# A change to a kernel

A Trainium2 kernel in raw Bass. Each change is traced through the code before it is run; then its result is given, and at the end why.

## The inputs

From the reference program:

~~~python
D_MODEL = 1024
BATCH = 1
SEQ = 128
DEPTH = 2
DEC_BATCH = 1
DEC_SEQ = 256
PAST_LEN = 128
GRID_W = 64
N_EVEN = (DEPTH + 1) // 2
N_ODD = DEPTH // 2
RMS_EPS = 1e-6
NEG_INF = -1e30
SSD_INNER = D_MODEL
SSD_HEADDIM = 64
SSD_HEADS = SSD_INNER // SSD_HEADDIM
SSD_GROUPS = 2
SSD_STATE = 128
SSD_CONV = 5
SSD_CHUNK = 128
SSD_XBC = SSD_INNER + 2 * SSD_GROUPS * SSD_STATE
HY_CH = D_MODEL
HY_ORDER = 2
HY_SHORT = 3
HY_BANDS = 16
HY_FEAT = 1 + 2 * HY_BANDS
HY_HID = 64
HY_MIN_DECAY = abs(math.log(1e-2) / 1.5)
HY_MAX_DECAY = abs(math.log(1e-2) / 0.3)
EVEN_IN = SSD_INNER + SSD_XBC + SSD_HEADS + 3 * HY_CH
EVEN_OUT = SSD_INNER + HY_CH
HEAD_DIM = 64
NA_HEADS = D_MODEL // 128
NA_WIDTH = NA_HEADS * HEAD_DIM
NA_WIN_R = 8
NA_WIN_C = 16
NA_QCB = 16
NA_KCB = NA_QCB + NA_WIN_C
MLA_HEADS = D_MODEL // 128
MLA_Q_RANK = D_MODEL // 4
MLA_KV_RANK = D_MODEL // 8
MLA_NOPE = 64
MLA_ROPE = 32
MLA_V = 64
MLA_QK = MLA_NOPE + MLA_ROPE
ROPE_FREQS = MLA_ROPE // 4
MOE_GROUPS = 4
~~~

The reference program's inputs, by name, type and shape:

~~~text
x_prompt: float32 [1, 128, 1024]
x_sample: float32 [1, 256, 1024]
state_ssd: float32 [1, 1, 2, 16, 64, 128]
cache_na_k: float32 [1, 1, 8, 128, 64]
cache_na_v: float32 [1, 1, 8, 128, 64]
cache_mla_ckv: float32 [1, 1, 128, 128]
cache_mla_krope: float32 [1, 1, 128, 32]
c: float32 [1, 1024]
c_ctx: float32 [1024]
w_ada: float32 [2, 1024, 6144]
b_ada: float32 [2, 6144]
norm_mix: float32 [2, 1024]
norm_ffn: float32 [2, 1024]
norm_final: float32 [1024]
ev_w_in: float32 [1, 1024, 5648]
ev_conv_w: float32 [1, 5, 1536]
ev_conv_b: float32 [1, 1536]
ssd_A_log: float32 [1, 2, 16]
ssd_dt_bias: float32 [1, 2, 16]
ssd_d: float32 [1, 16]
ssd_norm: float32 [1, 1024]
hy_conv_w: float32 [1, 3, 3072]
hy_conv_b: float32 [1, 3072]
hy_w1: float32 [1, 33, 64]
hy_b1: float32 [1, 64]
hy_w2: float32 [1, 64, 64]
hy_b2: float32 [1, 64]
hy_w3: float32 [1, 64, 4096]
hy_freq: float32 [1, 2, 64]
hy_bias: float32 [1, 2, 1024]
ev_w_out: float32 [1, 2048, 1024]
od_w_in: float32 [1, 1024, 1952]
mla_q_norm: float32 [1, 256]
mla_w_uq: float32 [1, 256, 768]
mla_kv_norm: float32 [1, 128]
mla_w_ukv: float32 [1, 128, 1024]
na_rel_bias: float32 [1, 8, 15, 31]
od_w_out: float32 [1, 1024, 1024]
moe_w_gr: float32 [2, 1024, 4]
moe_b_gr: float32 [2, 4]
moe_w_er: float32 [2, 1024, 32]
moe_b_er: float32 [2, 32]
moe_w_gate: float32 [2, 32, 1024, 256]
moe_w_up: float32 [2, 32, 1024, 256]
moe_w_down: float32 [2, 32, 256, 1024]
~~~

## The kernel

This version passes the check below. Parts that the changes do not touch are left out, as marked.

~~~python
from contextlib import ExitStack
import math
import numpy as np
import concourse.bass as bass
from concourse import mybir
F32 = mybir.dt.float32
I32 = mybir.dt.int32
BF16 = mybir.dt.bfloat16
ALU = mybir.AluOpType
ACT = mybir.ActivationFunctionType
AX_X = mybir.AxisListType.X
P = 128
D = 1024
KD = D // P
LP, LS = 128, 256
T = LP + LS
NT = T // P
SEGS = ((0, LP), (LP, T))
EPS = 1e-6
HEADS, HDIM, STATE, GROUPS = 16, 64, 128, 2
# ... lines 21 to 24 left out
HY_TAPS, HY_HID, HY_FEAT, HY_BANDS = 3, 64, 33, 16
COL_XBC, COL_DT, COL_HY = D, D + XBC, D + XBC + HEADS
AH, AD = 8, 64
GRID_W, WIN_R, WIN_C = 64, 8, 16
ROPE = 32
QK = AD + ROPE
QR = 256
E, PERG, NG, HID = 32, 8, 4, 256
CAP = 64
PAIRS = E // 2
ROUNDS = T // CAP
BIG = 1e30
SLOT, NSLOT = 4096, 6
ADA_AFTER = {("z", 3): (0, 4), ("z", 7): (0, 6), ("xbc", 3): (0, 8), ("xbc", 7): (0, 10), ("xbc", 11): (1, 0),
             ("hy", 0, 3): (1, 2), ("hy", 0, 7): (1, 4), ("hy", 1, 3): (1, 6), ("hy", 1, 7): (1, 8), ("hy", 2, 3): (1, 10)}
def stream_plan():
    first = [("ada", 0, b) for b in range(4)]
    for kind in [("z",)] * 2 + [("xbc",)] * 3 + [("hy", q) for q in range(3) for _ in range(2)]:
        block = kind + (sum(x[:-1] == kind for x in first),)
        first.append(block)
        l, b = ADA_AFTER.get(kind + (4 * block[-1] + 3,), (0, None))
# ... lines 46 to 64 stand in the diff
        for i in range(2):
            job(("ada", l, b + i), "dve", ("ada", l, b + i))
# ... lines 67 to 139 left out
    def moe(l):
        job(("ss", "ffn%d" % l), "act")
        job(("rt", l), "dve")
        for t in range(NT):
            for h in range(2):
                job(("htk", l, t, h), "act")
        job(("pos", l), "dve")
        job(("tbl", l), "dve")
        job(("MOE", l), "none")
        for k in range(KD):
# ... lines 150 to 174 stand in the diff
        job(("qm", h), "act")
# ... lines 176 to 182 stand in the diff
    job(("ss", "final"), "act")
    for t in range(NT):
        for h in range(2):
# ... lines 186 to 197 stand in the diff
        [("b_ada", 96)], [("hy_conv_w", 72)], [("ev_conv_w", 60)]]
PAR = {}
for i, tile in enumerate(ROWS):
    at = 0
# ... lines 202 to 207 left out
C_ID, C_GT, C_LE, C_LT, C_GE, C_ONE = (i * P for i in range(6))
NCST = 6 * P
def host_constants():
# ... lines 211 to 214 left out
    rev = (8 * (row + col == P - 1)).astype(np.float32)
# ... lines 216 to 230 left out
    feats = np.concatenate([feat(LP), feat(LS)], 1).astype(np.float32)
    deltas = np.linspace(abs(math.log(1e-2) / 1.5), abs(math.log(1e-2) / 0.3), D)
    t = np.concatenate([times(LP), times(LS)])
    decay = np.exp(-t[:, None] * deltas).astype(np.float32).reshape(NT, P, D)
# ... lines 235 to 241 stand in the diff
    ang = pos[:, None, :] * inv[None, :, None]
    rope = np.stack([np.stack([np.cos(ang), np.cos(ang)], 1), np.stack([-np.sin(ang), np.sin(ang)], 1)])
    rope = rope.reshape(2, ROPE, LS).transpose(1, 0, 2).astype(np.float32)
    slots = np.tile(np.arange(T), (P, 1)).astype(np.float32)
    small = np.concatenate([np.tile(np.arange(E) * CAP, (P, 1)), np.tile(np.arange(ROUNDS) * CAP, (P, 1)),
                            i[:, None] + 1, np.tile(np.arange(NT) * P, (P, 1)), np.tile(8 - np.arange(8), (P, 1)),
# ... lines 248 to 251 left out
def build_kernel(nc, A, K, outs):
    with ExitStack() as ctx:
        sems = {}
        def S(name):
            if name not in sems:
                sems[name] = ctx.enter_context(nc.semaphore(name))
            return sems[name]
        def sb(name, shape, dt=F32):
            return ctx.enter_context(nc.sbuf_tensor(name, shape, dt))
        ring = sb("ring", [P, NSLOT * SLOT])
        xT = sb("xT", [P, KD, T])
        hT = sb("hT", [P, KD, T])
# ... lines 264 to 269 left out
        scr = sb("scr", [P, 656])
        small = sb("small", [P, E + ROUNDS + 1 + NT + PERG + 4])
        sgn, pick, eps = small[:, -4:-3], small[:, -3:-1], small[:, -1:]
# ... lines 273 to 279 stand in the diff
        after, upto = cst[:, C_GT:C_GT + P], cst[:, C_LE:C_LE + P]
        before, since = cst[:, C_LT:C_LT + P], cst[:, C_GE:C_GE + P]
        ones = cst[:, C_ONE:C_ONE + P]
        def area(at, *shape):
            n = int(np.prod(shape))
            assert at + n <= 19712, (at, shape)
            v = ar[:, at:at + n]
            if len(shape) == 2:
                v = v.rearrange("p (a b) -> p a b", a=shape[0])
            if len(shape) == 3:
                v = v.rearrange("p (a b c) -> p a b c", a=shape[0], b=shape[1])
            return v
        prow = area(16000, 4, P)
# ... lines 293 to 299 stand in the diff
        btok = area(10752, NT, 2 * STATE)
# ... lines 301 to 338 left out
        fpar = area(14912, 4)
# ... lines 340 to 372 stand in the diff
        xsT = area(2048, 2, D)
# ... lines 374 to 394 left out
        def sq_base(which):
            return sum(n for i, (w, n) in enumerate(SQ_N) if i < [x for x, _ in SQ_N].index(which))
        MODS = ["mix0", "ffn0", "mix1", "ffn1", "final"]
        done = S("pe_done")
        taken = {"act": S("act_took"), "dve": S("dve_took")}
        def full(eng, *name):
            eng.wait_ge(done, JOB[name] + 1)
        def took(eng, *name):
            i = JOB[name]
            if TAKER[i] == "none" and name[0] == "U":
                i += 1
# ... lines 406 to 412 stand in the diff
            def __call__(self, ins):
# ... lines 414 to 436 left out
        def block_view(b):
            s = slot(LOAD_AT[b])
            if b == ("od", 3):
                return s[:, 0:8 * 416].rearrange("p (k n) -> p k n", k=8)
            return s.rearrange("p (k n) -> p k n", k=16 if b[0] == "wout" else 8)
# ... lines 442 to 448 left out
        block = ctx.enter_context(nc.Block())
        @block.sync
        def _(sp):
            for t in range(NT):
                src = A["x_prompt"][0] if t == 0 else A["x_sample"][0, (t - 1) * P:t * P, :]
                sp.dma_start(xrow[:, t, :], src).then_inc(S("x_in"), 16)
            def static_load(k, first_after_experts):
                s = k % NSLOT
                if k >= NSLOT and not first_after_experts:
                    sp.wait_ge(done, LAST_USE[LOADS[k - NSLOT]] + 1)
                sp.dma_start(block_view(LOADS[k]), block_source(LOADS[k])).then_inc(S("full%d" % s), 16)
            def pair_loads(l, n, b, first):
                for part, name in enumerate(("moe_w_gate", "moe_w_up", "moe_w_down")):
                    s = expert_slot(b, part)
                    if first:
# ... lines 464 to 469 stand in the diff
                        sp.wait_ge(S("gu_done%d" % l) if part < 2 else S("down_done%d" % l), n - 1)
                    pair = n % PAIRS
                    src = A[name][l].rearrange("(q e) (p k) n -> q p e (k n)", e=2, p=P)
                    src = src[pair] if isinstance(pair, int) else src[bass.ds(pair, 1)].rearrange("q p e m -> (q p) e m")
                    dst = ring[:, s * SLOT:(s + 1) * SLOT].rearrange("p (e m) -> p e m", e=2)
# ... lines 475 to 499 left out
        def _(pe):
            state = {"i": 0}
            def open_bank(*name):
# ... lines 503 to 511 stand in the diff
                n = in_.shape[0]
                return nc.tensor.transpose(out, in_, ident[0:n, 0:n])
            def arrived(b):
                k = LOAD_AT[b]
                pe.wait_ge(S("full%d" % (k % NSLOT)), 16 * (k // NSLOT + 1))
            def project(name, w, col, rhs, width=T, m=P, k0=KD):
                ps = open_bank(*name)
                for k in range(k0):
                    last = mm(ps[0:m, 0:width], w[:, k, col:col + m], rhs[:, k, 0:width], k == 0, k == k0 - 1)
                last.then_inc(done, 1)
# ... lines 522 to 541 left out
            def sum_squares(which, src, n):
                ps = open_bank("ss", which)
                for k in range(n):
                    pe.wait_ge(S("sq"), sq_base(which) + k + 1)
                    last = mm(ps[:, 0:T], ones, src[:, k, :], k == 0, k == n - 1)
                last.then_inc(done, 1)
# ... lines 548 to 739 left out
            def moe(l):
# ... lines 741 to 764 left out
                for c in range(2):
                    pe.wait_ge(S("onehot"), 2 * l + c + 1)
                    for r in range(ROUNDS):
                        for par_ in range(2):
                            for t in range(NT):
                                at = 2 * PAIRS * (c * ROUNDS + r)
# ... lines 771 to 773 left out
                    if c == 0:
# ... lines 775 to 782 stand in the diff
                     ("x_ps", "x_act", "x_dve", "gu_done", "hid", "ht_done", "ht_act", "down_done", "d_act", "d_dve")}
# ... lines 784 to 848 left out
                for k in range(KD):
                    ps = open_bank("yTr", l, k)
                    pe.wait_ge(S("yc"), NT * (l + 1))
                    for t in range(NT):
                        last = tr(ps[:, t * P:(t + 1) * P], yc[:, t, k * P:(k + 1) * P])
                    last.then_inc(done, 1)
# ... lines 855 to 931 stand in the diff
            tr(ps[:, 0:P], ckctok)
            tr(ps[0:QK, P:2 * P], kr96).then_inc(done, 1)
# ... lines 934 to 940 left out
            for h in range(AH):
# ... lines 942 to 945 left out
                ps = open_bank("km", h)
                mm(ps[0:AD, :], wukv[:, h * 2 * AD:h * 2 * AD + AD], ckvT, True, True).then_inc(done, 1)
            for t in range(4):
# ... lines 949 to 968 stand in the diff
                project(("odout", m), block_view(("odout", m // 4)), m % 4 * P, oT)
            moe(1)
            sum_squares("final", area(sq_at["final"], KD, T), KD)
# ... lines 972 to 979 left out
        def _(act):
# ... lines 981 to 998 left out
            def root(which, width):
                full(act, "ss", which)
                A_(rstd, bank("ss", which)[:, 0:T], ACT.Sqrt, bias=eps[:, 0:1], scale=1.0 / width).then_inc(taken["act"], 1)
            def squares(which, src, n, *product):
                dst = area(sq_at[which], n, T)
                for k in range(n):
                    if product:
                        took(act, *product, k)
                    A_(dst[:, k, :], src[:, k, :], ACT.Square).then_inc(S("sq"), 1)
# ... lines 1008 to 1184 left out
            moe(0)
            squares("mix1", xT, KD, "yTr", 0)
# ... lines 1187 to 1241 stand in the diff
                last = A_(kmT[AD:QK, h, T:T + P], bank("mctx")[AD:QK, P:2 * P], ACT.Copy)
            last.then_inc(taken["act"], 1)
            full(act, "ckvtok")
            A_(ckto, bank("ckvtok")[:, 0:P], ACT.Copy)
            A_(krto, bank("ckvtok")[:, P:P + QK], ACT.Copy).then_inc(taken["act"], 1)
# ... lines 1247 to 1249 left out
            for h in range(AH):
                full(act, "qm", h)
                A_(qmT[0:QK, h, :], bank("qm", h)[0:QK, 0:T], ACT.Copy).then_inc(taken["act"], 1)
                full(act, "km", h)
                A_(kmT[0:AD, h, :], bank("km", h)[0:AD, :], ACT.Copy).then_inc(taken["act"], 1)
# ... lines 1255 to 1261 stand in the diff
            for t in range(NT):
                for h in range(2):
                    full(act, "out", t, h)
                    A_(fino[:, t, h * 512:(h + 1) * 512], bank("out", t, h)[:, :], ACT.Copy).then_inc(taken["act"], 1)
                took(act, "out", t, 1)
                dst = outs[0][0] if t == 0 else outs[1][0, (t - 1) * P:t * P, :]
# ... lines 1268 to 1271 left out
        def _(dve):
            TT, TS, STT = nc.vector.tensor_tensor, nc.vector.tensor_scalar, nc.vector.scalar_tensor_tensor
# ... lines 1274 to 1278 left out
            def take(ins):
                ins.then_inc(taken["dve"], 1)
# ... lines 1281 to 1500 left out
            def moe(l):
# ... lines 1502 to 1610 left out
                for t in range(NT):
                    dve.wait_ge(S("yg%d" % t), 16 * (l + 1))
                    link(TS(yc[:, t, :], yg[t][:, 0, :], ysw[:, t:t + 1], None, mult))
# ... lines 1614 to 1662 stand in the diff
            for k in range(2):
                STT(out=latT[:, k, :], in0=latT[:, k, :], scalar=col("mla_q_norm", k), in1=rstd, op0=mult, op1=mult).then_inc(S("qn"), 1)
            took(dve, "ss", "kv")
# ... lines 1666 to 1671 stand in the diff
                last = nc.vector.stream_shuffle(qrv[:, h, :], qr[:, h, :], SWAP)
            link(last)
# ... lines 1674 to 1680 stand in the diff
            link(nc.vector.reciprocal(rstd, rstd))
            for k in range(KD):
                STT(out=hT[:, k, :], in0=xT[:, k, :], scalar=col("norm_final", k), in1=rstd, op0=mult, op1=mult).then_inc(S("fin"), 1)
        @block.gpsimd
        def _(pool):
            dma = pool.dma_start
# ... lines 1687 to 1718 left out
            for which, (block, b) in enumerate(((LOADS[len(FIRST) - 6], 0), (LOADS[len(FIRST) - 5], 1))):
# ... lines 1720 to 1725 left out
                else:
                    for o in range(2):
                        dma(hyb[:, :, o, :], A["hy_bias"][0, o].rearrange("(b n) -> b n", b=2).partition_broadcast(P))\
# ... lines 1729 to 1735 stand in the diff
                dma(wr[:, :, NG:NG + E], A["moe_w_er"][l].rearrange("(k p) n -> p k n", p=P)).then_inc(sem, 16)
                dma(rbias[:, 0:NG], A["moe_b_gr"][l].partition_broadcast(P)).then_inc(sem, 16)
                dma(rbias[:, NG:NG + E], A["moe_b_er"][l].partition_broadcast(P)).then_inc(sem, 16)
                dma(slotrow, K["k_slots"]).then_inc(sem, 16)
                sq = area(sq_at["ffn%d" % l], KD, T)
# ... lines 1741 to 1744 left out
                    nc.gpsimd.tensor_tensor(sq[:, 0, :], sq[:, 0, :], sq[:, k, :], ALU.add).then_inc(S("sqsum"), 1)
# ... lines 1746 to 1784 left out
                src = outs_d[l].rearrange("(c t p) n -> t p c n", c=2, p=P)
                for t in range(NT):
                    dma(yg[t], src[t]).then_inc(S("yg%d" % t), 16)
            moe(0)
            full(pool, "yTr", 0, KD - 1)
            dma(kctok.rearrange("p (h c) -> p h c", h=AH), A["cache_na_k"][0, 0].rearrange("h t c -> t h c")).then_inc(S("nactx_in"), 16)
            dma(vctok.rearrange("p (h c) -> p h c", h=AH), A["cache_na_v"][0, 0].rearrange("h t c -> t h c")).then_inc(S("nactx_in"), 16)
# ... lines 1792 to 1815 stand in the diff
        'ssd_dt_bias', 'ssd_d', 'ssd_norm', 'hy_conv_w', 'hy_conv_b', 'hy_w1', 'hy_b1', 'hy_w2', 'hy_b2', 'hy_w3',
        'hy_freq', 'hy_bias', 'ev_w_out', 'od_w_in', 'mla_q_norm', 'mla_w_uq', 'mla_kv_norm', 'mla_w_ukv',
# ... lines 1818 to 1820 left out
def kernel(**inputs):
# ... lines 1822 to 1826 left out
    arrays, given, consts, outs = {}, {}, {}, []
    for name in _INS:
        a = _np.ascontiguousarray(inputs[name])
        arrays[f"in_{name}_dram"] = a
        given[name] = nc.dram_tensor(f"in_{name}_dram", a.shape, _mybir.dt.from_np(a.dtype), kind="ExternalInput").ap()
    for name, a in host_constants().items():
        a = _np.ascontiguousarray(a)
        arrays[f"in_{name}_dram"] = a
        consts[name] = nc.dram_tensor(f"in_{name}_dram", a.shape, _mybir.dt.from_np(a.dtype), kind="ExternalInput").ap()
# ... lines 1836 to 1840 left out
~~~

## The check

Each version is built for the chip and then run in the instruction-level simulator with its race detector on. The run must end, and the outputs must be finite and agree with the reference within bounds. A version can fail by a data race, a semaphore race, a deadlock, NaN or inf, wrong values, a read of memory that it has not written, or a refusal by the build. The simulator fills memory that was never written with NaN and refuses most reads of bytes that still belong to an earlier tile. The race detector takes semaphore waits and drains, with what follows from them, as order. Queue order serves between TensorE's matmuls and transposes, except in the row-tile case below; on another engine it does not order a compute instruction's write after an earlier compute instruction's read, whatever the distance. It also counts as data races, when nothing orders them, two engines on one PSUM bank and 32-partition quadrant, reads included; two matmuls from different row tiles of one tiling mode into one bank and quadrant; and two Pool instructions in which different Q7 cores both read or both write the same 16 partitions, the cores being counted from each operand's start partition. A wait on an engine's compute instruction covers its earlier compute instructions. Most reads of SBUF or PSUM bytes last written under another tensor's name are refused, padding included.

## Change 1, to the kernel above

~~~diff
--- before.py
+++ after.py
@@ -46,19 +46,19 @@
         if b is not None:
             first += [("ada", l, b), ("ada", l, b + 1)]
     first += [("wout", b) for b in range(4)]
-    second = [("od", b) for b in range(4)] + [("odout", b) for b in range(2)]
+    second = [("od", b) for b in (3, 0, 1, 2)] + [("odout", b) for b in range(2)]
     return first, second
 FIRST, SECOND = stream_plan()
 LOADS = FIRST + SECOND
 LOAD_AT = {n: k for k, n in enumerate(LOADS)}
 HY_SLOTS = [k % NSLOT for k in (len(FIRST) - 6, len(FIRST) - 5)]
 assert len(FIRST) % NSLOT == 3 and len(SECOND) % NSLOT == 0 and 3 * PAIRS % NSLOT == 0
-TURNS = [(i, h) for h in range(AH) for i in ("p", 0, 1)]
+TURNS = [(kind, i, g) for kind in ("na", "ml") for g in range(AH // 2) for i in ("p", 0, 1)]
 QUADS = [(t, q) for t in range(NT) for q in range(4)]
 def bank_plan():
     j = []
-    def job(name, by, block=None):
-        j.append((name, by, block))
+    def job(name, by, block=None, bank=None):
+        j.append((name, by, block, bank))
     def ada(l, b):
         for i in range(2):
             job(("adaw", l, b + i), "act")
@@ -150,25 +150,13 @@
             job(("yTr", l, k), "dve")
     moe(0)
     job(("ss", "mix1"), "act")
+    for c in range(4):
+        job(("lat", c), "act", ("od", 3) if c == 3 else None)
     for c in range(8):
         job(("qk", c), "act", ("od", c // 4) if c % 4 == 3 else None)
-    for t in range(NT):
-        job(("v", t), "act", ("od", 2) if t == 2 else None)
-    for c in range(4):
-        job(("lat", c), "act", ("od", 3) if c == 3 else None)
-    job(("ktok",), "act")
-    job(("kctx",), "act")
-    def heads(kind):
-        for n in range(-2, len(TURNS) + 1):
-            if n + 2 < len(TURNS):
-                job((kind,) + TURNS[n + 2], "dve")
-            if 0 <= n < len(TURNS):
-                job((kind + "t",) + TURNS[n], "act")
-            if n >= 1:
-                job((kind + "o",) + TURNS[n - 1], "act")
-    heads("na")
-    job(("ss", "q"), "act")
-    job(("ss", "kv"), "act")
+        if c == 2:
+            job(("ss", "q"), "act")
+            job(("ss", "kv"), "act")
     job(("mctx",), "act")
     job(("ckvtok",), "act")
     for h in range(AH):
@@ -176,7 +164,19 @@
         job(("km", h), "act")
     for t in range(4):
         job(("vm", t), "act")
-    heads("ml")
+    for t in range(NT):
+        job(("v", t), "act", ("od", 2) if t == 2 else None)
+    job(("ktok",), "act")
+    job(("kctx",), "act")
+    for n in range(-2, len(TURNS) + 1):
+        if n + 2 < len(TURNS):
+            for a in range(2):
+                job(("score", n + 2, a), "act", None, (n + 2) % 2 * 2 + a)
+        if 0 <= n < len(TURNS):
+            job(("turned", n, 0), "act", None, 4)
+            job(("turned", n, 1), "dve", None, 5)
+        if n >= 1:
+            job(("mixed", n - 1), "act", None, 6 + (n - 1) % 2)
     for m in range(KD):
         job(("odout", m), "dve", ("odout", m // 4) if m % 4 == 3 else None)
     moe(1)
@@ -186,12 +186,24 @@
             job(("out", t, h), "act")
     return j
 PLAN = bank_plan()
-JOB = {n: i for i, (n, _, _) in enumerate(PLAN)}
+JOB = {n: i for i, (n, _, _, _) in enumerate(PLAN)}
 assert len(JOB) == len(PLAN)
-TAKER = [by for _, by, _ in PLAN]
+TAKER = [by for _, by, _, _ in PLAN]
 RANK = [TAKER[:i].count(TAKER[i]) + 1 for i in range(len(PLAN))]
-LAST_USE = {b: i for i, (_, _, b) in enumerate(PLAN) if b is not None}
+LAST_USE = {b: i for i, (_, _, b, _) in enumerate(PLAN) if b is not None}
 assert set(LAST_USE) == set(LOADS)
+def bank_order():
+    at, held, banks, prior = 7, {}, [], []
+    for i, (_, _, _, bank) in enumerate(PLAN):
+        if bank is None:
+            bank = at = (at + 1) % 8
+        banks.append(bank)
+        prior.append(held.get(bank))
+        held[bank] = i
+    return banks, prior
+BANK, PRIOR = bank_order()
+LAST_SCORES_NA = ("score", len(TURNS) // 2 - 1, 1)
+LAST_MIXED = ("mixed", len(TURNS) - 1)
 HY_LOADS = 8
 ROWS = [[("c_ctx", 8), ("c", 8), ("norm_mix", 16), ("norm_ffn", 16), ("norm_final", 8), ("ssd_norm", 8),
          ("mla_q_norm", 2), ("mla_kv_norm", 1), ("ev_conv_b", 12), ("hy_conv_b", 24)],
@@ -235,7 +247,7 @@
     q = np.arange(LS) % GRID_W
     c0 = np.clip(q - WIN_C // 2, 0, GRID_W - WIN_C)
     ok = (q[None, :] >= c0[:, None]) & (q[None, :] < c0[:, None] + WIN_C)
-    mask = np.where(ok, 0.0, -8.0 * BIG).astype(np.float32).reshape(2, P, LS)
+    mask = np.where(ok, 0.0, -BIG).astype(np.float32).reshape(2, P, LS)[:, ::-1]
     nf = ROPE // 4
     inv = 10000.0 ** (-np.arange(nf) / nf)
     pos = np.stack([np.arange(LS) // GRID_W, np.arange(LS) % GRID_W])
@@ -273,7 +285,8 @@
         cond = par[:, 2 * P + NROWS[2]:2 * P + NROWS[2] + 2 * KD + 30]
         counti = sb("counti", [P, 1], I32)
         ar = sb("arena", [P, 19712])
-        banks = [ctx.enter_context(nc.psum_tensor("bank%d" % i, [P, 512], F32)) for i in range(8)]
+        psum = ctx.enter_context(nc.psum_tensor("bank", [P, 8, 512], F32))
+        banks = [psum[:, i, :] for i in range(8)]
         rows_d = [nc.dram_tensor("rows%d" % l, (T, D), F32).ap() for l in range(2)]
         outs_d = [nc.dram_tensor("expert_rows%d" % l, (2 * T, D), F32).ap() for l in range(2)]
         ident = cst[:, C_ID:C_ID + P]
@@ -293,7 +306,7 @@
         d2 = area(16512, 2)
         d8 = area(16514, P)
         xrow = area(8192, NT, D)
-        sq_at = {"mix0": 3072, "ssd": 6144, "ffn0": 6144, "mix1": 0, "q": 15872, "kv": 16640, "ffn1": 0, "final": 0}
+        sq_at = {"mix0": 3072, "ssd": 6144, "ffn0": 6144, "mix1": 0, "ffn1": 0, "final": 0}
         szT = area(0, KD, T)
         xbcT = area(3072, KX, T)
         xtok = area(7680, NT, D)
@@ -340,33 +353,36 @@
         farg = area(14916, T)
         fk = area(15300, T)
         h1 = area(15684, T)
-        qkT = area(0, 8, T)
-        vtok = area(3072, NT, 512)
-        kcT = area(4608, 4, P)
-        kctok, vctok = area(5120, 512), area(5632, 512)
+        qT = area(0, 4, T)
+        kT = area(1536, 4, 4 * P)
+        vtok = area(3584, NT, 512)
+        vctok = area(5120, 512)
+        kctok = area(5632, 512)
         ktok = area(6144, 512)
-        ncsc = [area(at, T) for at in (7168, 7552, 9728)]
-        npt = area(7936, 2, T)
-        nbias = area(8704, 2, LS)
-        nmask = area(9216, 2, LS)
-        rope = area(10752, 2, LS)
-        latT = area(11264, 4, T)
-        wuq = area(12800, 2, AH * QK)
-        wukv = area(14336, AH * 2 * AD)
-        ckvT = area(15360, 4 * P)
-        vm = area(15872, 4, 512)
-        sqq = area(sq_at["q"], 2, T)
-        rkv = area(17920, T)
-        ckto = area(18304, P)
-        krto = area(18432, QK)
-        ckctok = area(18528, P)
-        kr96 = area(18656, QK)
-        nrows = area(18752, 3, 4)
-        krot = area(18768, LS)
-        rev = area(19024, P)
-        qmT = area(0, AH, T)
-        kmT = area(3072, AH, 512)
-        qrot = area(8704, AH * LS)
+        latT = area(6656, 4, T)
+        rope = area(8192, 2, LS)
+        ckvT = area(8704, 4 * P)
+        qmT = area(9216, AH, T)
+        kmT = area(12288, AH, 4 * P)
+        vm = area(16384, 4, 512)
+        ckto = area(18432, P)
+        krto = area(18560, QK)
+        ckctok = area(18656, P)
+        kr96 = area(18784, QK)
+        nrows = area(18880, 3, 4, 2)
+        krot = area(18904, LS)
+        rev = area(19160, P)
+        nmask = scr[:, 0:512].rearrange("p (i n) -> p i n", i=2)
+        mla = ring[:, 3 * SLOT:4 * SLOT]
+        wuq = mla[:, 0:1536].rearrange("p (k n) -> p k n", k=2)
+        wukv = mla[:, 1536:2560]
+        sqq = mla[:, 2560:3328].rearrange("p (k n) -> p k n", k=2)
+        sqkv, rkv = mla[:, 3328:3712], mla[:, 3712:4096]
+        nbias = ring[:, 4 * SLOT:5 * SLOT].rearrange("p (i h n) -> p i h n", i=2, h=AH)
+        heads_at = ring[:, 5 * SLOT:6 * SLOT]
+        prob = [heads_at[:, 768 * b:768 * b + 768].rearrange("p (a n) -> p a n", a=2) for b in range(3)]
+        probT = [heads_at[:, 2304 + 768 * b:3072 + 768 * b].rearrange("p (a n) -> p a n", a=2) for b in range(2)]
+        qrot = heads_at[:, 0:AH * LS]
         oT = hT
         fino = area(4096, NT, D)
         xs = area(0, 2, D)
@@ -406,7 +422,7 @@
             if TAKER[i] != "none":
                 eng.wait_ge(taken[TAKER[i]], RANK[i])
         def bank(*name):
-            return banks[JOB[name] % 8]
+            return banks[BANK[JOB[name]]]
         class Chain:
             def __init__(self, eng, name):
                 self.eng, self.sem, self.n = eng, S(name), 0
@@ -464,6 +480,8 @@
                         last = max(k for k in range(len(FIRST) if l == 0 else len(LOADS)) if k % NSLOT == s)
                         if l == 0 and s in HY_SLOTS:
                             sp.wait_ge(done, JOB[("inv", 1, 1, 1, 3)] + 1)
+                        elif l == 1 and s >= 3:
+                            sp.wait_ge(done, JOB[(("vm", 3), LAST_SCORES_NA, LAST_MIXED)[s - 3]] + 1)
                         else:
                             sp.wait_ge(done, LAST_USE[LOADS[last]] + 1)
                     else:
@@ -503,9 +521,9 @@
                 i = state["i"]
                 assert PLAN[i][0] == name, (PLAN[i][0], name)
                 state["i"] += 1
-                if i >= 8:
-                    took(pe, *PLAN[i - 8][0])
-                return banks[i % 8]
+                if PRIOR[i] is not None:
+                    took(pe, *PLAN[PRIOR[i]][0])
+                return banks[BANK[i]]
             def mm(out, lhsT, rhs, start, stop_):
                 return nc.tensor.matmul(out, lhsT, rhs, start=start, stop=stop_, skip_group_check=True)
             def tr(out, in_):
@@ -775,8 +793,9 @@
                         last.then_inc(S("tbl0"), 1)
                 last.then_inc(done, 1)
                 assert PLAN[state["i"]][0] == ("MOE", l)
-                for j in range(state["i"] - 8, state["i"]):
-                    took(pe, *PLAN[j][0])
+                held = {BANK[j]: PLAN[j][0] for j in range(state["i"])}
+                for b in range(8):
+                    took(pe, *held[b])
                 state["i"] += 1
                 r = trips(pe, l)
                 s = {x: S("%s%d" % (x, l)) for x in
@@ -855,77 +874,19 @@
             moe(0)
             sum_squares("mix1", area(sq_at["mix1"], KD, T), KD)
             mixer_input(2)
+            arrived(("od", 3))
+            for c in range(3):
+                project(("lat", c), block_view(("od", 3)), c * P, hT)
+            project(("lat", 3), block_view(("od", 3)), QR + P - AD, hT, m=QK)
             for c in range(8):
                 if c % 4 == 0:
                     arrived(("od", c // 4))
                 project(("qk", c), block_view(("od", c // 4)), c % 4 * P, hT)
-            arrived(("od", 2))
-            for t in range(NT):
-                ps = open_bank("v", t)
-                w = block_view(("od", 2))
-                for k in range(KD):
-                    last = mm(ps[:, :], hT[:, k, t * P:(t + 1) * P], w[:, k, :], k == 0, k == KD - 1)
-                last.then_inc(done, 1)
-            arrived(("od", 3))
-            for c in range(3):
-                project(("lat", c), block_view(("od", 3)), c * P, hT)
-            project(("lat", 3), block_view(("od", 3)), QR + P - AD, hT, m=QK)
-            ps = open_bank("ktok")
-            took(pe, "lat", 3)
-            for c in range(4):
-                last = tr(ps[:, c * P:(c + 1) * P], qkT[:, 4 + c, 0:P])
-            last.then_inc(done, 1)
-            ps = open_bank("kctx")
-            pe.wait_ge(S("nactx_in"), 16 * 5)
-            for c in range(4):
-                last = tr(ps[:, c * P:(c + 1) * P], kctok[:, c * P:(c + 1) * P])
-            last.then_inc(done, 1)
-            took(pe, "kctx")
-            def heads(kind, scores, values, first):
-                def turned(n, i, h):
-                    ps = open_bank(kind + "t", i, h)
-                    pe.wait_ge(S("prob"), first + n + 1)
-                    for j in range(1 if i == "p" else 3):
-                        last = tr(ps[:, j * P:(j + 1) * P], ncsc[n % 3][:, j * P:(j + 1) * P])
-                    last.then_inc(done, 1)
-                def mixed(n, i, h):
-                    hp = slice((h % 2) * AD, (h % 2 + 1) * AD)
-                    nk = 1 if i == "p" else 3
-                    b = n % 2
-                    ps = open_bank(kind + "o", i, h)
-                    took(pe, kind + "t", i, h)
-                    for j in range(nk):
-                        last = mm(ps[hp, 0:P], values(i, h, j), npt[:, b, j * P:(j + 1) * P], j == 0, j == nk - 1)
-                    last.then_inc(done, 1)
-                for n in range(-2, len(TURNS) + 1):
-                    if n + 2 < len(TURNS):
-                        scores(*TURNS[n + 2])
-                    if 0 <= n < len(TURNS):
-                        turned(n, *TURNS[n])
-                    if n >= 1:
-                        mixed(n - 1, *TURNS[n - 1])
-            def na_values(i, h, j):
-                if j == 2:
-                    return vctok[:, h * AD:(h + 1) * AD]
-                return vtok[:, j if i == "p" else 1 + j, h * AD:(h + 1) * AD]
-            def na_scores(i, h):
-                hp = slice((h % 2) * AD, (h % 2 + 1) * AD)
-                ps = open_bank("na", i, h)
-                q0 = 0 if i == "p" else LP + i * P
-                q = qkT[hp, h // 2, q0:q0 + P]
-                if i == "p":
-                    last = mm(ps[:, 0:P], q, qkT[hp, 4 + h // 2, 0:P], True, True)
-                else:
-                    mm(ps[:, 0:LS], q, qkT[hp, 4 + h // 2, LP:T], True, False)
-                    pe.wait_ge(S("nbias%d" % i), 32 * (h + 1))
-                    mm(ps[:, 0:LS], rev, nbias[:, i, :], False, True)
-                    last = mm(ps[:, LS:T], q, kcT[hp, h // 2, :], True, True)
-                last.then_inc(done, 1)
-            heads("na", na_scores, na_values, 0)
-            sum_squares("q", sqq, 2)
-            ps = open_bank("ss", "kv")
-            pe.wait_ge(S("sq"), sq_base("kv") + 1)
-            mm(ps[:, 0:T], ones, area(sq_at["kv"], T), True, True).then_inc(done, 1)
+                if c == 2:
+                    sum_squares("q", sqq, 2)
+                    ps = open_bank("ss", "kv")
+                    pe.wait_ge(S("sq"), sq_base("kv") + 1)
+                    mm(ps[:, 0:T], ones, sqkv, True, True).then_inc(done, 1)
             ps = open_bank("mctx")
             pe.wait_ge(S("mctx_in"), 16 * 2)
             pe.wait_ge(S("kr0"), 1)
@@ -949,20 +910,80 @@
                 ps = open_bank("vm", t)
                 rhs = wukv.rearrange("p (h c) -> p h c", h=AH)[:, :, AD:2 * AD]
                 mm(ps[:, :].rearrange("p (h c) -> p h c", h=AH), ckvT[:, t * P:(t + 1) * P], rhs, True, True).then_inc(done, 1)
-            pe.wait_ge(S("roped"), 2)
-            took(pe, "km", AH - 1)
-            took(pe, "qm", AH - 1)
-            took(pe, "vm", 3)
-            def ml_scores(i, h):
-                ps = open_bank("ml", i, h)
+            arrived(("od", 2))
+            for t in range(NT):
+                ps = open_bank("v", t)
+                w = block_view(("od", 2))
+                for k in range(KD):
+                    last = mm(ps[:, :], hT[:, k, t * P:(t + 1) * P], w[:, k, :], k == 0, k == KD - 1)
+                last.then_inc(done, 1)
+            ps = open_bank("ktok")
+            took(pe, "qk", 7)
+            for c in range(4):
+                last = tr(ps[:, c * P:(c + 1) * P], kT[:, c, 0:P])
+            last.then_inc(done, 1)
+            ps = open_bank("kctx")
+            pe.wait_ge(S("nactx_in"), 16 * 5)
+            for c in range(4):
+                last = tr(ps[:, c * P:(c + 1) * P], kctok[:, c * P:(c + 1) * P])
+            last.then_inc(done, 1)
+            def scores(n):
+                kind, i, g = TURNS[n]
                 q0 = 0 if i == "p" else LP + i * P
+                ps = [open_bank("score", n, a) for a in range(2)]
+                if kind == "na":
+                    if n == 0:
+                        took(pe, "kctx")
+                    nk = P if i == "p" else LS + P
+                    k0 = 0 if i == "p" else LP
+                    for a in range(2):
+                        hp = slice(a * AD, (a + 1) * AD)
+                        last = mm(ps[a][:, 0:nk], qT[hp, g, q0:q0 + P], kT[hp, g, k0:k0 + nk], True, i == "p")
+                        if i == "p":
+                            last.then_inc(done, 1)
+                    if i != "p":
+                        if g == 0:
+                            pe.wait_ge(S("nmasked"), i + 1)
+                        for a in range(2):
+                            mm(ps[a][:, 0:LS], rev, nbias[:, i, 2 * g + a, :], False, True).then_inc(done, 1)
+                    return
+                if g == 0 and i == "p":
+                    pe.wait_ge(S("roped"), 2)
+                for a in range(2):
+                    h = 2 * g + a
+                    keys = kmT[0:QK, h, 0:P] if i == "p" else kmT[0:QK, h, P:4 * P]
+                    mm(ps[a][:, 0:(P if i == "p" else 3 * P)], qmT[0:QK, h, q0:q0 + P], keys, True, True).then_inc(done, 1)
+            def turned(n):
+                nk = 1 if TURNS[n][1] == "p" else 3
+                pe.wait_ge(S("prob"), n + 1)
+                for a in range(2):
+                    ps = open_bank("turned", n, a)
+                    for j in range(nk):
+                        last = tr(ps[:, j * P:(j + 1) * P], prob[n % 3][:, a, j * P:(j + 1) * P])
+                    last.then_inc(done, 1)
+            def mixed(n):
+                kind, i, g = TURNS[n]
                 nk = 1 if i == "p" else 3
-                keys = kmT[0:QK, h, 0:P] if i == "p" else kmT[0:QK, h, P:4 * P]
-                mm(ps[:, 0:nk * P], qmT[0:QK, h, q0:q0 + P], keys, True, True).then_inc(done, 1)
-            def ml_values(i, h, j):
-                return vm[:, j if i == "p" else 1 + j, h * AD:(h + 1) * AD]
-            heads("ml", ml_scores, ml_values, len(TURNS))
-            took(pe, "mlo", 1, AH - 1)
+                ps = open_bank("mixed", n)
+                for a in range(2):
+                    took(pe, "turned", n, a)
+                for j in range(nk):
+                    for a in range(2):
+                        hv = slice((2 * g + a) * AD, (2 * g + a + 1) * AD)
+                        if kind == "na":
+                            v = vctok[:, hv] if j == 2 else vtok[:, j if i == "p" else 1 + j, hv]
+                        else:
+                            v = vm[:, j if i == "p" else 1 + j, hv]
+                        last = mm(ps[a * AD:(a + 1) * AD, 0:P], v, probT[n % 2][:, a, j * P:(j + 1) * P], j == 0, j == nk - 1)
+                last.then_inc(done, 1)
+            for n in range(-2, len(TURNS) + 1):
+                if n + 2 < len(TURNS):
+                    scores(n + 2)
+                if 0 <= n < len(TURNS):
+                    turned(n)
+                if n >= 1:
+                    mixed(n - 1)
+            took(pe, *LAST_MIXED)
             for m in range(KD):
                 if m % 4 == 0:
                     arrived(("odout", m // 4))
@@ -1187,55 +1208,22 @@
             root("mix1", D)
             took(act, "ada", 1, 11)
             shift(2, 1, 0)
-            for c in range(8):
-                full(act, "qk", c)
-                A_(qkT[:, c, :], bank("qk", c)[:, 0:T], ACT.Copy).then_inc(taken["act"], 1)
-            for t in range(NT):
-                full(act, "v", t)
-                A_(vtok[:, t, :], bank("v", t)[:, :], ACT.Copy).then_inc(taken["act"], 1)
             for c in range(4):
                 m = QK if c == 3 else P
                 full(act, "lat", c)
                 A_(latT[0:m, c, :], bank("lat", c)[0:m, 0:T], ACT.Copy).then_inc(taken["act"], 1)
-            full(act, "ktok")
-            A_(ktok, bank("ktok")[:, :], ACT.Copy).then_inc(taken["act"], 1)
-            full(act, "kctx")
-            A_(kcT[:, :, :], bank("kctx")[:, :].rearrange("p (c n) -> p c n", c=4), ACT.Copy).then_inc(taken["act"], 1)
-            took(act, "kctx")
-            act.dma_start(outs[3][0, 0].rearrange("h t c -> t h c"), ktok.rearrange("p (h c) -> p h c", h=AH)).then_inc(S("cache_out"), 16)
-            act.dma_start(outs[4][0, 0].rearrange("h t c -> t h c"), vtok[:, 0, :].rearrange("p (h c) -> p h c", h=AH)).then_inc(S("cache_out"), 16)
-            def heads(kind, scale, chunk0, first):
-                def exps(n):
-                    b = n % 3
-                    sc = ncsc[b][:, 0:(1 if TURNS[n][0] == "p" else 3) * P]
-                    act.wait_ge(S("negm"), first + n + 1)
-                    A_(sc, sc, ACT.Exp, bias=nrows[:, b, 0:1], scale=scale, accum_out=nrows[:, b, 1:2]).then_inc(S("expd"), 1)
-                def take_turned(n, i, h):
-                    b = n % 2
-                    nk = 1 if i == "p" else 3
-                    full(act, kind + "t", i, h)
-                    if n >= 2:
-                        full(act, kind + "o", *TURNS[n - 2])
-                    A_(npt[:, b, 0:nk * P], bank(kind + "t", i, h)[:, 0:nk * P], ACT.Copy).then_inc(taken["act"], 1)
-                def take_mixed(i, h):
-                    full(act, kind + "o", i, h)
-                    hp = slice((h % 2) * AD, (h % 2 + 1) * AD)
-                    q0 = 0 if i == "p" else LP + i * P
-                    A_(oT[hp, chunk0 + h // 2, q0:q0 + P], bank(kind + "o", i, h)[hp, 0:P], ACT.Copy).then_inc(taken["act"], 1)
-                for n in range(-2, len(TURNS) + 1):
-                    if 0 <= n < len(TURNS):
-                        take_turned(n, *TURNS[n])
-                    if n >= 1:
-                        take_mixed(*TURNS[n - 1])
-                    if n + 2 < len(TURNS):
-                        exps(n + 2)
-            heads("na", AD ** -0.5, 0, 0)
-            act.wait_ge(S("cache_out"), 32)
-            squares("q", latT, 2)
-            A_(area(sq_at["kv"], T), latT[:, 2, :], ACT.Square).then_inc(S("sq"), 1)
-            root("q", QR)
-            full(act, "ss", "kv")
-            A_(rkv, bank("ss", "kv")[:, 0:T], ACT.Sqrt, bias=eps[:, 0:1], scale=1.0 / P).then_inc(taken["act"], 1)
+            took(act, "lat", 2)
+            for k in range(2):
+                A_(sqq[:, k, :], latT[:, k, :], ACT.Square).then_inc(S("sq"), 1)
+            A_(sqkv, latT[:, 2, :], ACT.Square).then_inc(S("sq"), 1)
+            for c in range(8):
+                full(act, "qk", c)
+                dst = qT[:, c, :] if c < 4 else kT[:, c - 4, 0:T]
+                A_(dst, bank("qk", c)[:, 0:T], ACT.Copy).then_inc(taken["act"], 1)
+                if c == 2:
+                    root("q", QR)
+                    full(act, "ss", "kv")
+                    A_(rkv, bank("ss", "kv")[:, 0:T], ACT.Sqrt, bias=eps[:, 0:1], scale=1.0 / P).then_inc(taken["act"], 1)
             full(act, "mctx")
             A_(ckvT[:, T:T + P], bank("mctx")[:, 0:P], ACT.Copy)
             for h in range(AH):
@@ -1255,7 +1243,44 @@
             for t in range(4):
                 full(act, "vm", t)
                 A_(vm[:, t, :], bank("vm", t)[:, :], ACT.Copy).then_inc(taken["act"], 1)
-            heads("ml", QK ** -0.5, 4, len(TURNS))
+            for t in range(NT):
+                full(act, "v", t)
+                A_(vtok[:, t, :], bank("v", t)[:, :], ACT.Copy).then_inc(taken["act"], 1)
+            full(act, "ktok")
+            A_(ktok, bank("ktok")[:, :], ACT.Copy).then_inc(taken["act"], 1)
+            full(act, "kctx")
+            A_(kT[:, :, T:T + P], bank("kctx")[:, :].rearrange("p (c n) -> p c n", c=4), ACT.Copy).then_inc(taken["act"], 1)
+            took(act, "kctx")
+            act.dma_start(outs[3][0, 0].rearrange("h t c -> t h c"), ktok.rearrange("p (h c) -> p h c", h=AH)).then_inc(S("cache_out"), 16)
+            act.dma_start(outs[4][0, 0].rearrange("h t c -> t h c"), vtok[:, 0, :].rearrange("p (h c) -> p h c", h=AH)).then_inc(S("cache_out"), 16)
+            def exps(n):
+                kind, i, g = TURNS[n]
+                b, w = n % 3, (1 if i == "p" else 3) * P
+                scale = (AD if kind == "na" else QK) ** -0.5
+                act.wait_ge(S("negm"), n + 1)
+                if n >= 3:
+                    full(act, "turned", n - 3, 1)
+                for a in range(2):
+                    A_(prob[b][:, a, 0:w], bank("score", n, a)[:, 0:w], ACT.Exp, bias=nrows[:, b, 1, a:a + 1], scale=scale,
+                       accum_out=nrows[:, b, 2, a:a + 1]).then_inc(taken["act"], 1)
+            def take_turned(n):
+                w = (1 if TURNS[n][1] == "p" else 3) * P
+                full(act, "turned", n, 0)
+                if n >= 2:
+                    full(act, "mixed", n - 2)
+                A_(probT[n % 2][:, 0, 0:w], bank("turned", n, 0)[:, 0:w], ACT.Copy).then_inc(taken["act"], 1)
+            def take_mixed(n):
+                kind, i, g = TURNS[n]
+                q0 = 0 if i == "p" else LP + i * P
+                full(act, "mixed", n)
+                A_(oT[:, (0 if kind == "na" else 4) + g, q0:q0 + P], bank("mixed", n)[:, 0:P], ACT.Copy).then_inc(taken["act"], 1)
+            for n in range(-2, len(TURNS) + 1):
+                if n + 2 < len(TURNS):
+                    exps(n + 2)
+                if 0 <= n < len(TURNS):
+                    take_turned(n)
+                if n >= 1:
+                    take_mixed(n - 1)
             moe(1)
             squares("final", xT, KD, "yTr", 1)
             root("final", D)
@@ -1614,49 +1639,42 @@
                     STT(out=yc[:, t, :], in0=yg[t][:, 1, :], scalar=ysw[:, NT + t:NT + t + 1], in1=yc[:, t, :], op0=mult, op1=add)\
                         .then_inc(S("yc"), 1)
                 add_gated(("yTr", l), l, 40)
-            def heads(kind, scale, first):
-                def scores(n):
-                    i, h = TURNS[n]
-                    b = n % 3
-                    nk = 1 if i == "p" else 3
-                    full(dve, kind, i, h)
-                    if n >= 3:
-                        full(dve, kind + "t", *TURNS[n - 3])
-                    ps = bank(kind, i, h)
-                    if kind == "na" and i != "p":
-                        TT(ncsc[b][:, 0:LS], ps[:, 0:LS], nmask[:, i, :], add)
-                        take(COPY(ncsc[b][:, LS:T], ps[:, LS:T]))
-                    else:
-                        take(COPY(ncsc[b][:, 0:nk * P], ps[:, 0:nk * P]))
-                    took(dve, kind, i, h)
-                    link(RED(nrows[:, b, 2:3], ncsc[b][:, 0:nk * P], AX_X, ALU.max))
-                    TS(nrows[:, b, 0:1], nrows[:, b, 2:3], -scale, None, mult).then_inc(S("negm"), 1)
-                def normalise(n):
-                    b = n % 3
-                    nk = 1 if TURNS[n][0] == "p" else 3
-                    dve.wait_ge(S("expd"), first + n + 1)
-                    link(nc.vector.reciprocal(nrows[:, b, 3:4], nrows[:, b, 1:2]))
-                    TS(ncsc[b][:, 0:nk * P], ncsc[b][:, 0:nk * P], nrows[:, b, 3:4], None, mult).then_inc(S("prob"), 1)
-                for n in range(-2, len(TURNS)):
-                    if n >= 0:
-                        normalise(n)
-                    if n + 2 < len(TURNS):
-                        scores(n + 2)
+            def top_scores(n):
+                kind, i, g = TURNS[n]
+                b, w = n % 3, (1 if i == "p" else 3) * P
+                scale = (AD if kind == "na" else QK) ** -0.5
+                for a in range(2):
+                    full(dve, "score", n, a)
+                if n >= 3:
+                    took(dve, "score", n - 3, 1)
+                b0 = BANK[JOB[("score", n, 0)]]
+                link(RED(nrows[:, b, 0, :], psum[:, b0:b0 + 2, 0:w], AX_X, ALU.max))
+                TS(nrows[:, b, 1, :], nrows[:, b, 0, :], -scale, None, mult).then_inc(S("negm"), 1)
+            def normalise(n):
+                b, w = n % 3, (1 if TURNS[n][1] == "p" else 3) * P
+                for a in range(2):
+                    took(dve, "score", n, a)
+                link(nc.vector.reciprocal(nrows[:, b, 3, :], nrows[:, b, 2, :]))
+                for a in range(2):
+                    last = TS(prob[b][:, a, 0:w], prob[b][:, a, 0:w], nrows[:, b, 3, a:a + 1], None, mult)
+                last.then_inc(S("prob"), 1)
+            def take_turned(n):
+                w = (1 if TURNS[n][1] == "p" else 3) * P
+                full(dve, "turned", n, 1)
+                if n >= 2:
+                    full(dve, "mixed", n - 2)
+                take(COPY(probT[n % 2][:, 1, 0:w], bank("turned", n, 1)[:, 0:w]))
             moe(0)
             gain(2, 1, "norm_mix", 8, 11)
             norm(2)
+            took(dve, "lat", 3)
             dve.wait_ge(S("nactx_in"), 16 * 5)
-            heads("na", AD ** -0.5, 0)
-            took(dve, "lat", 3)
-            took(dve, "nao", 1, AH - 1)
             cos, sin = rope[AD:QK, 0, :], rope[AD:QK, 1, :]
             kr = latT[AD:QK, 3, LP:T]
             link(nc.vector.stream_shuffle(krot[AD:QK, :], kr, SWAP))
             TT(krot[AD:QK, :], krot[AD:QK, :], sin, mult)
             link(TT(kr, kr, cos, mult))
             link(TT(kr, kr, krot[AD:QK, :], add))
-            full(dve, "nao", 1, AH - 1)
-            dve.wait_ge(S("cache_out"), 32)
             COPY(kmT[AD:QK, :, 0:T], over(latT[AD:QK, 3, :], AH, False)).then_inc(S("roped"), 1)
             took(dve, "ss", "q")
             link(nc.vector.reciprocal(rstd, rstd))
@@ -1666,6 +1684,7 @@
             link(nc.vector.reciprocal(rkv, rkv))
             STT(out=ckvT[:, 0:T], in0=latT[:, 2, :], scalar=col("mla_kv_norm", 0), in1=rkv, op0=mult, op1=mult).then_inc(S("ckvn"), 1)
             took(dve, "qm", AH - 1)
+            full(dve, "qk", 7)
             qr = qmT[AD:QK, :, LP:T]
             qrv = qrot[AD:QK, :].rearrange("p (h n) -> p h n", h=AH)
             for h in range(AH):
@@ -1674,7 +1693,14 @@
             TT(qrv, qrv, over(sin, AH, False), mult)
             link(TT(qr, qr, over(cos, AH, False), mult))
             TT(qr, qr, qrv, add).then_inc(S("roped"), 1)
-            heads("ml", QK ** -0.5, len(TURNS))
+            dve.wait_ge(S("roped"), 2)
+            for n in range(-2, len(TURNS)):
+                if n >= 0:
+                    normalise(n)
+                if n + 2 < len(TURNS):
+                    top_scores(n + 2)
+                if n >= 0:
+                    take_turned(n)
             add_gated(("odout",), 1, 16)
             moe(1)
             took(dve, "ss", "final")
@@ -1729,7 +1755,7 @@
                             .then_inc(S("hypar_in"), 16)
                 dma(decay[b], K["k_decay"][:, :, b * 512:(b + 1) * 512].rearrange("t p n -> p t n")).then_inc(S("hypar_in"), 16)
             def moe(l):
-                took(pool, *(("inv", 1, 1, 1, 3) if l == 0 else ("mlo", 1, AH - 1)))
+                took(pool, *(("inv", 1, 1, 1, 3) if l == 0 else LAST_MIXED))
                 full(pool, "inv", 1, 1, 1, 3)
                 sem = S("router_in%d" % l)
                 dma(wr[:, :, 0:NG], A["moe_w_gr"][l].rearrange("(k p) n -> p k n", p=P)).then_inc(sem, 16)
@@ -1792,24 +1818,29 @@
             dma(nmask, K["k_mask"].rearrange("i p n -> p i n")).then_inc(S("nactx_in"), 16)
             dma(rope[AD:QK, :, :], K["k_rope"]).then_inc(S("nactx_in"), 16)
             dma(rev, K["k_rev"]).then_inc(S("nactx_in"), 16)
+            nc.gpsimd.memset(kr96[:, 0:AD], 0.0).then_inc(S("kr0"), 1)
+            dma(ckctok, A["cache_mla_ckv"][0, 0]).then_inc(S("mctx_in"), 16)
+            dma(kr96[:, AD:QK], A["cache_mla_krope"][0, 0]).then_inc(S("mctx_in"), 16)
+            full(pool, "lat", 3)
+            dma(wuq, A["mla_w_uq"][0].rearrange("(k p) n -> p k n", p=P)).then_inc(S("wmla_in"), 16)
+            dma(wukv, A["mla_w_ukv"][0]).then_inc(S("wmla_in"), 16)
             def bias_load(i, h):
                 tab = A["na_rel_bias"]
                 for pr_ in range(2):
                     base = h * 465 + (6 - 2 * i + pr_) * 31 - (GRID_W - WIN_C)
                     src = bass.AP(tab.tensor, base, [[1, GRID_W], [31, LS // GRID_W], [1, GRID_W]])
-                    dst = nbias[pr_ * GRID_W:(pr_ + 1) * GRID_W, i, :].rearrange("p (a c) -> p a c", a=LS // GRID_W)
-                    dma(dst, src).then_inc(S("nbias%d" % i), 16)
-            bias_load(0, 0)
-            bias_load(1, 0)
-            nc.gpsimd.memset(kr96[:, 0:AD], 0.0).then_inc(S("kr0"), 1)
-            dma(ckctok, A["cache_mla_ckv"][0, 0]).then_inc(S("mctx_in"), 16)
-            dma(kr96[:, AD:QK], A["cache_mla_krope"][0, 0]).then_inc(S("mctx_in"), 16)
-            dma(wuq, A["mla_w_uq"][0].rearrange("(k p) n -> p k n", p=P)).then_inc(S("wmla_in"), 16)
-            dma(wukv, A["mla_w_ukv"][0]).then_inc(S("wmla_in"), 16)
-            for h in range(1, AH):
-                for i in range(2):
-                    full(pool, "na", i, h - 1)
+                    dst = nbias[pr_ * GRID_W:(pr_ + 1) * GRID_W, i, h, :].rearrange("p (a c) -> p a c", a=LS // GRID_W)
+                    dma(dst, src).then_inc(S("nbias"), 16)
+            full(pool, "qk", 3)
+            for i in range(2):
+                for h in range(AH):
                     bias_load(i, h)
+            pool.wait_ge(S("nactx_in"), 16 * 5)
+            for i in range(2):
+                pool.wait_ge(S("nbias"), 16 * 2 * AH * 2)
+                nc.gpsimd.tensor_tensor(nbias[:, i], nbias[:, i], nmask[:, i, :].unsqueeze(1).to_broadcast([P, AH, LS]), ALU.add)\
+                    .then_inc(S("nmasked"), 1)
+            moe(1)
             moe(1)
 _INS = ['x_prompt', 'x_sample', 'state_ssd', 'cache_na_k', 'cache_na_v', 'cache_mla_ckv', 'cache_mla_krope', 'c', 'c_ctx',
         'w_ada', 'b_ada', 'norm_mix', 'norm_ffn', 'norm_final', 'ev_w_in', 'ev_conv_w', 'ev_conv_b', 'ssd_A_log',
~~~

### Trace

1. Hunks in order.
- Stream plan: `od` order becomes 3, 0, 1, 2. TURNS now holds head pairs over both kinds.
- bank_plan: `lat` moves first, `ss q/kv` follow qk 2, and score/turned/mixed jobs get fixed banks. bank_order builds BANK and PRIOR.
- Mask becomes -BIG with reversed rows.
- PSUM becomes one tensor of 8 banks.
- Arena map: new offsets; nmask goes to scr, and MLA weights, biases and probabilities go to ring slots 3, 4, 5.
- sync: expert loads for slots 3 to 5 get later waits.
- PE: open_bank, the MOE wait and the layer-1 mixer are rewritten.
- ACT: copies reordered, Exp read straight from PSUM, accumulators in nrows.
- DVE: top_scores reduces two banks; normalise is rewritten and take_turned is new.
- Pool: took LAST_MIXED; MLA and bias loads reordered; masked bias add; one extra `moe(1)` line.

2. Ring slots. len(FIRST) % 6 is 3, so od 3 is in slot 3, od 0 in 4, od 1 in 5, od 2 in 0, odout in 1 and 2. Slot 3 spans 4096 columns and od 3 uses 3328 of them. Does sqq at 2560 overwrite weights that PE still reads? ACT passes `full(act, "lat", 3)` in its c loop before the Squares, so no. Pool's wuq and wukv loads follow `full(pool, "lat", 3)`. nbias in slot 4 follows `full(pool, "qk", 3)`, the last use of od 0. qrot in slot 5 follows `full(dve, "qk", 7)`.

3. Expert loads of layer 1: slot 3 waits for vm 3, after wuq, wukv, sqq and rkv have been read. Slot 4 waits for the last na score, the last nbias reader. Slot 5 waits for LAST_MIXED, whose PE work follows both probT copies. The three choices match the three owners.

4. Banks by hand. n=0: scores in 0, 1. n=1: 2, 3. n=2: 0, 1 again, with PRIOR being score 0. `took(pe, ...)` there waits for ACT's Exp, and ACT waited `negm` n+1, which follows the DVE reduction by `link`. So the two-bank read psum[:, b0:b0+2, 0:w] cannot meet a later PE write. turned uses 4 (act) and 5 (dve); mixed uses 6 and 7 alternately. n=23, the last: scores in 2, 3, mixed in 7. LAST_MIXED is ("mixed", 23).

5. Do ACT increments follow RANK order? Plan per n: score n+2 (two), turned n 0, mixed n-1. ACT runs exps(n+2), take_turned(n), take_mixed(n-1): the same. For the earlier part, lat 0-3, qk 0-2, ss q, ss kv, qk 3-7 match the ACT loop with its `if c == 2`. PE opens banks in that order too.

6. Score matmuls. For a sample turn, nk=384 from column 128 of kT reaches 511, including the context keys written at T..T+P; `took(pe, "kctx")` at n=0 covers them. The row tiles a=0 and a=1 write different banks. The bias matmul, with full K, adds on set bits over the same columns without start. mixed writes partitions 0-63 and 64-127 of one bank with full K; the Trainium skill's PSUM page states that a first matmul clears only its own quadrants, so the interleaved groups stand.

7. Probability buffers. prob is three deep: exps(n) at n>=3 waits for turned n-3. probT is two deep, guarded by mixed n-2 on both takers. The DVE accumulator reads wait with `took` on both scores. nrows shape (3,4,2) is 24 words, 18880 to 18904, flush with krot. qrot shares bytes with prob, and `dve.wait_ge(S("roped"), 2)` precedes the first negm. These close.

8. Mask. The bias path is rev (8 times an exchange) times (bias + mask). The mask is row-reversed as the bias layout is, and 8 times -1e30 gives the former -8e30. Finite. The Pool add waits for nbias 64*i-independent: 16*2*8*2 = 512, i.e. all 32 DMAs, and for nactx 80 for the mask. Both are full totals.

9. The Pool tail. The new text ends `.then_inc(S("nmasked"), 1)`, `moe(1)`, `moe(1)`. The first is marked as added, the second is context, and the hunk's count of 29 new lines includes both. Is one of them in a loop or a definition? Both stand at the level of the Pool block. So Pool traces the layer-1 expert work twice, whereas PE, ACT, DVE each call `moe(1)` once.

10. What does the second call do? `took(pool, *LAST_MIXED)` and `full(...)` already hold. It reissues the wr and rbias loads on router_in1 and the slotrow load. Then `sq = area(sq_at["ffn1"], KD, T)` is columns 0 to 3072, and `tensor_tensor(sq[:, 0, :], sq[:, 0, :], sq[:, k, :], ALU.add)` reads and writes there. Waits on printed semaphores compare with >= against values that the first call already reached; the omitted lines 1741 to 1744 are not visible, but no other engine makes a second set of increments for layer 1.

11. Who else uses those bytes then? ACT runs `squares("final", xT, KD, "yTr", 1)` into area(0, 8, 384), the same 3072 columns. That is ordered behind the first call's yg DMAs through yc and yTr, but Pool after issuing those DMAs goes on without waiting for them or for ACT. PE's final sum_squares also reads the area. Nothing printed orders the second Pool sums with these: a write-write and a read-write overlap.

12. Further along, the second call repeats `dma(yg[t], src[t])` with new increments, while DVE reads yg[t] for yc after only the first 16*(l+1). Middle lines 1746 to 1784 hold gathers and the trip loop; if they wait on exact or cleared semaphores, Pool may instead hang. That part is left out, and the overlap of step 11 comes before it in Pool's order.

13. Weighing. The attention rewrite closes at each visited place. The doubled `moe(1)` on Pool alone is certain in the code, and its first visible consequence is unordered access to the arena's columns 0 to 3072 against ACT's final squares. A hang in the unseen loop, or a semaphore complaint about the repeated increments, ranks behind. The forecast is a data race.

Verdict before the run: it fails with a data race (chance of passing: 5 in 100).

### Result

The version failed with a data race.

~~~text
RaceCondition: Single-core race (core 0)
READ(arena) without proper synchronization with prior op WRITE(arena) that updates yg2 to 32, but this READ only waited on yg2 >= 16. The prior op is SDMA packets on SWDGE queue 0 (qPoolDynamic) engines 0,1,2,3,4,5,6,7,8,9,10,11,12,13,14,15 (#146 on engine 0).
Prior Instruction I-7534 :  PL DMACopy out=[dt.float32@arena_set:[[19712, 128], [1024, 2], [1, 1024]]] in=[dt.float32@expert_rows1_set+262144:[[1024, 128], [393216, 2], [1, 1024]]] queue=qPoolDynamic mode=Copy oob_is_err=True cce_op=AluOpType.bypass single_packet=False ant_dge_precooked=False  update:S[yg2]+=16
Current Instruction I-7543 :  PL TensorTensor wait:S[sq]>=37 out=[dt.float32@arena_set:[[19712, 128], [1, 384]]] in=[dt.float32@arena_set:[[19712, 128], [1, 384]], dt.float32@arena_set+384:[[19712, 128], [1, 384]]] op=AluOpType.add  update:S[sqsum]++1
~~~

## Trying a fix

Step 9 found the doubled Pool `moe(1)`. I-7543 is its sum for k = 1, reading arena columns 0 and 384 onward; I-7534 is the first call's `dma(yg[t], src[t])` for t = 2, raising yg2 to 32. Only one call may remain.

~~~diff
--- before.py
+++ after.py
@@ -1842,5 +1842,4 @@
                     .then_inc(S("nmasked"), 1)
             moe(1)
-            moe(1)
 _INS = ['x_prompt', 'x_sample', 'state_ssd', 'cache_na_k', 'cache_na_v', 'cache_mla_ckv', 'cache_mla_krope', 'c', 'c_ctx',
         'w_ada', 'b_ada', 'norm_mix', 'norm_ffn', 'norm_final', 'ev_w_in', 'ev_conv_w', 'ev_conv_b', 'ssd_A_log',
~~~

With one call, Pool issues the layer-1 work once, as PE, ACT and DVE do, and nothing on Pool sums the squares area after the yg copies. No count elsewhere relies on the second call. The remaining risk is a fault hidden behind this one: the final squares and norm, or wrong values from the reversed mask or the new head order. The run had already passed the attention section without a race, so a pass is likely. Chance of passing: 90 in 100.

The patched version passed the check.

The run confirms that the fault is gone and that no second one was hidden behind it in the simulator; the patched version was not run on a chip. The patch cures the fault and gives up no overlap and no part of the attention change. Two sentences of the forecast need care. "Nothing on Pool sums the squares area after the yg copies" holds for layer 1's copies only: layer 1's sums follow layer 0's. "No count elsewhere relies on the second call" was a guess at left-out lines.

## Why change 1 failed

The message gives the gap: the second call's sum reads bytes that the first call's DMA writes, and the read had waited for yg2 only at 16, while that DMA raises it to 32. The rule is on the Trainium skill's DMA page: only the full completion count says that a DMA's data has landed, and the queue that issued it gives no such order. With one call, layer 1's sums precede its own gathers, and layer 0's gathers are followed by DVE's waits on the yg semaphores and Pool's wait for `yTr` of layer 0.

On a chip. A chip could be harmed too (inferred, not run): a Pool add could overwrite expert rows that DVE still needs, or a late DMA could overwrite the add.

The trace in hindsight. The forecast of a data race was right. Step 9 decided it by counting the calls on each engine. Step 11 had the key fact, that Pool goes on "without waiting for them", but paired the sums with ACT's final squares.

Step 13 is false in "its first visible consequence is unordered access to the arena's columns 0 to 3072 against ACT's final squares". The reported pair is the first call's yg2 DMA and the second call's first sum. The run stopped there, so it decided neither the ACT pair nor step 12's repeated gathers and possible hang, which rested on left-out lines. The patched version has no second call to cause any of them. Its pass supports the closings of steps 2 to 8 in the simulator only.

To carry over. When a call is added to one engine's stream, count that call on every engine, then check the repeated body's first reads and writes against the DMAs that the first body left in flight.
